# A change to a kernel

A Trainium2 kernel in raw Bass. Each change is traced through the code before it is run; then its result is given, and at the end why.

## The inputs

From the reference program:

~~~python
D_MODEL = 1024
BATCH = 1
SEQ = 512
DEPTH = 2
N_MIXERS = 2
N_NSA_LAYERS = (DEPTH + 1) // 2
N_FOX_LAYERS = DEPTH // 2
HEAD_DIM = 64
N_HEADS = D_MODEL // HEAD_DIM
HQ = N_HEADS * HEAD_DIM
NSA_GROUPS = 4
NSA_REP = N_HEADS // NSA_GROUPS
NSA_KV = NSA_GROUPS * HEAD_DIM
CMP_LEN = 32
CMP_STRIDE = 16
SEL_LEN = 64
N_SEL = 16
WINDOW = 512
PHI_HIDDEN = 256
Q_CHUNK = 64
N_BRANCH = 3
NSA_PROJ = HQ + 6 * NSA_KV + N_BRANCH * N_HEADS
FORCE_SCORE = 1e4
FOX_BLOCK = 128
FOX_PROJ = 3 * HQ + N_HEADS
D_FF = 2816
CONV_WIDTH = 3
ROPE_THETA = 10000.0
ALPHA = (2 * DEPTH) ** 0.25
BETA = (8 * DEPTH) ** -0.25
LN_EPS = 1e-5
kernel_name = "nsa_fox_interleaved_deepnorm_convffn"
_drawn_inputs = setup_inputs
def setup_inputs(seed: int = 0) -> dict:
    key = jax.random.key(seed)
    ks = jax.random.split(key, 24)
    nrm = jax.random.normal
    f32 = jnp.float32
    NA, NF = N_NSA_LAYERS, N_FOX_LAYERS
    return {
        "x": nrm(ks[0], (BATCH, SEQ, D_MODEL), f32),
        "nsa_w_in": nrm(ks[1], (NA, D_MODEL, NSA_PROJ), f32) * D_MODEL ** -0.5,
        "nsa_b_gate": nrm(ks[2], (NA, N_BRANCH * N_HEADS), f32) * 0.1,
        "nsa_pe": nrm(ks[3], (NA, CMP_LEN, HEAD_DIM), f32) * 0.1,
        "nsa_phik_w1": nrm(ks[4], (NA, CMP_LEN * HEAD_DIM, PHI_HIDDEN), f32) * (CMP_LEN * HEAD_DIM) ** -0.5,
        "nsa_phik_b1": nrm(ks[5], (NA, PHI_HIDDEN), f32) * 0.02,
        "nsa_phik_w2": nrm(ks[6], (NA, PHI_HIDDEN, HEAD_DIM), f32) * PHI_HIDDEN ** -0.5,
        "nsa_phiv_w1": nrm(ks[7], (NA, CMP_LEN * HEAD_DIM, PHI_HIDDEN), f32) * (CMP_LEN * HEAD_DIM) ** -0.5,
        "nsa_phiv_b1": nrm(ks[8], (NA, PHI_HIDDEN), f32) * 0.02,
        "nsa_phiv_w2": nrm(ks[9], (NA, PHI_HIDDEN, HEAD_DIM), f32) * PHI_HIDDEN ** -0.5,
        "nsa_w_o": nrm(ks[10], (NA, HQ, D_MODEL), f32) * HQ ** -0.5 * BETA,
        "fox_w_in": nrm(ks[11], (NF, D_MODEL, FOX_PROJ), f32) * D_MODEL ** -0.5,
        "fox_b_f": jax.random.uniform(ks[12], (NF, N_HEADS), f32, 1.0, 5.0),
        "fox_w_o": nrm(ks[13], (NF, HQ, D_MODEL), f32) * HQ ** -0.5 * BETA,
        "ffn_w_up": nrm(ks[14], (DEPTH, D_MODEL, 2 * D_FF), f32) * D_MODEL ** -0.5,
        "ffn_conv_w": nrm(ks[15], (DEPTH, CONV_WIDTH, 2 * D_FF), f32) * CONV_WIDTH ** -0.5,
        "ffn_conv_b": nrm(ks[16], (DEPTH, 2 * D_FF), f32) * 0.02,
        "ffn_w_down": nrm(ks[17], (DEPTH, D_FF, D_MODEL), f32) * D_FF ** -0.5 * BETA,
        "ln1_g": 1.0 + nrm(ks[18], (DEPTH, D_MODEL), f32) * 0.02,
        "ln1_b": nrm(ks[19], (DEPTH, D_MODEL), f32) * 0.02,
        "ln2_g": 1.0 + nrm(ks[20], (DEPTH, D_MODEL), f32) * 0.02,
        "ln2_b": nrm(ks[21], (DEPTH, D_MODEL), f32) * 0.02,
    }
def setup_inputs(seed=0):
    import zlib
    import numpy as np
    out = dict(_drawn_inputs(seed))
    spreads = {}
    factors = {'nsa_b_gate': 8.0,
     'nsa_pe': 5.609,
     'nsa_phik_w1': 2.995,
     'nsa_phik_b1': 58.251,
     'nsa_phik_w2': 2.926,
     'nsa_phiv_b1': 8.0,
     'ffn_conv_b': 6.115}
    for name, (base, spread) in spreads.items():
        noise = np.random.default_rng([zlib.crc32(name.encode()), seed]).standard_normal(out[name].shape)
        drawn = base * np.exp(spread * noise) if base else spread * noise
        out[name] = __import__('jax').numpy.asarray(drawn.astype(out[name].dtype))
    for name, factor in factors.items():
        out[name] = (out[name] * factor).astype(out[name].dtype)
    return out
~~~

## The kernel

This version passes the check below. Parts that the changes do not touch are left out, as marked.

~~~python
from contextlib import ExitStack
import concourse.bass as bass
from concourse import mybir
F32 = mybir.dt.float32
F32R = mybir.dt.float32r
BF16 = mybir.dt.bfloat16
ALU = mybir.AluOpType
ACT = mybir.ActivationFunctionType
AX = mybir.AxisListType
P = 128
D, SEQ, DEPTH = 1024, 512, 2
HD = 64
HEADS = D // HD
GROUPS, REP = 4, 4
KV = GROUPS * HD
CMP_LEN, CMP_STRIDE, PHI = 32, 16, 256
NCMP = (SEQ - CMP_LEN) // CMP_STRIDE + 1
NG = 3 * HEADS
FF = 2816
FB = FF // P
KB = D // P
QT = SEQ // P
LP = CMP_LEN // 2
ALPHA = (2 * DEPTH) ** 0.25
EPS = 1e-5
SCALE = HD ** -0.5
NEG = -1e30
FLOOR = -1e28
R = 3
C_NSA = 0
C_WO0 = C_NSA + 4 + 4 * GROUPS
C_UP0 = C_WO0 + KB
C_DN0 = C_UP0 + 2 * FB
C_FOX = C_DN0 + 3 * KB
C_WO1 = C_FOX + 3 * KB
C_UP1 = C_WO1 + KB
C_DN1 = C_UP1 + 2 * FB
C_END = C_DN1 + 3 * KB
DN_BLOCKS = (8, 8, FB - 16)
# ... lines 40 to 46 stand in the diff
def build_trunk(nc, t, out):
    with ExitStack() as ctx:
        def sb(name, shape, dt=F32):
            return ctx.enter_context(nc.sbuf_tensor(name, shape, dt))
        def sem(name):
            return ctx.enter_context(nc.semaphore(name))
        xh = sb("xh", [P, KB, SEQ], F32R)
        xl = sb("xl", [P, KB, SEQ], F32R)
        raw = sb("raw", [P, R, KB, P])
        wh = sb("wh", [P, R, KB, P], F32R)
        wl = sb("wl", [P, R, KB, P], F32R)
        work = sb("work", [P, 5 * SEQ])
# ... lines 59 to 62 left out
        onesd = sb("onesd", [P, P])
# ... lines 64 to 71 left out
        eps = sb("eps", [P, 1])
# ... lines 73 to 85 left out
        ps = ctx.enter_context(nc.psum_tensor("ps", [P, 8, 512], F32))
# ... lines 87 to 105 left out
        prologue, nsa, fox, (onat,), (gh, gl) = overlay(
# ... lines 107 to 115 left out
            [("gh", [P, FB, SEQ], F32R), ("gl", [P, FB, SEQ], F32R)])
        w1k, w1v, _, kc2, kp, wg_raw, wg_h, wg_l = prologue
        oh, ol = nsa[0:2]
        qh, ql, ka, kb, vh, vl, qf = ([nsa[2 + n], nsa[9 + n]] for n in range(7))
        cosT, sinT = nsa[16:18]
        oh2, ol2 = fox[0:2]
        fqh, fql, fkh, fkl, fvh, fvl, biasq, biask = ([fox[2 + n], fox[10 + n]] for n in range(8))
        wf_raw, wf_h, wf_l, fz, fe, fone, fcum = fox[18:25]
        xnat = z[:, :, :].rearrange("p (m a) s -> p m (a s)", m=QT)
        tmpf, rot1, rot2 = (work[:, n * SEQ:(n + 1) * SEQ] for n in range(3))
# ... lines 126 to 134 stand in the diff
        s_wl = sem("w_lo")
        s_wu = sem("w_used")
        s_ld = [sem(f"loaded{n}") for n in range(12)]
        s_cst = sem("consts_ready")
# ... lines 139 to 160 left out
        s_pl = sem("proj_lo")
# ... lines 162 to 172 left out
        s_ol = sem("o_lo")
# ... lines 174 to 184 left out
        s_ct = sem("cmp_probs_turned")
        s_cc = sem("cmp_probs_copied")
        s_fw = sem("forget_w_split")
# ... lines 188 to 193 stand in the diff
        s_c1 = sem("conv_tap1")
        s_c2 = sem("conv_tap0")
        s_gelu = sem("gelu")
# ... lines 197 to 211 stand in the diff
        s_y = sem("affine_dve")
        s_ya = sem("affine_act")
# ... lines 214 to 219 left out
        def _(sp):
# ... lines 221 to 228 left out
            def load(c, slot, src, nk=KB):
                if not isinstance(c, int) or c >= R:
                    sp.wait_ge(s_wl, c - (R - 1))
                sp.dma_start(raw[:, slot, 0:nk, :], src).then_inc(s_raw[slot], 16)
            def cols(w, a):
                return w[:, bass.ds(a, P)].rearrange("(k p) c -> p k c", p=P)
# ... lines 235 to 277 left out
            def load_ffn(l, c_up, c_dn):
# ... lines 279 to 286 left out
                with sp.Fori(0, KB) as i:
                    for r in range(3):
                        nk = DN_BLOCKS[r]
                        src = dn[r * 8 * P:(r * 8 + nk) * P, bass.ds(i * P, P)].rearrange("(k p) c -> p k c", p=P)
                        load(c_dn + 3 * i + r, (c_dn + r) % R, src, nk)
            load_out(C_WO0, t["nsa_w_o"][0])
            load_ffn(0, C_UP0, C_DN0)
            w_fox = t["fox_w_in"][0]
            for r in range(3):
                load(C_FOX + r, (C_FOX + r) % R, cols(w_fox, r * D))
# ... lines 297 to 303 stand in the diff
                if used is not None:
                    sp.wait_ge(s_sc, used)
                sp.dma_start(biasq[par][2:4, :, :].bitcast(F32), t["cum"][0:2, bass.ds(2 * pair, 2), :]).then_inc(s_bl[par], 16)
# ... lines 307 to 314 stand in the diff
                    for r in range(3):
                        load(C_FOX + 3 * pair + r, (C_FOX + r) % R, cols(w_fox, pair * P + r * D))
                    load_rows(pair, par, NSA_UNITS + 8 * (2 * i + par + 1))
            load_out(C_WO1, t["fox_w_o"][0])
            load_ffn(1, C_UP1, C_DN1)
# ... lines 320 to 326 left out
        def _(pool):
# ... lines 328 to 341 left out
            def rope_pool(g, k):
# ... lines 343 to 347 left out
                if n:
                    pool.wait_ge(s_pl, n)
                nc.gpsimd.tensor_tensor(rot1, tmpf if k == 0 else qf[par][:, k - 2, :], cosT[:, :], ALU.mult).then_inc(s_r1, 1)
                pool.wait_ge(s_r1, rn + 1)
                pool.wait_ge(s_r2, rn + 1)
                nc.gpsimd.tensor_tensor(rot1, rot1, rot2, ALU.add).then_inc(s_r3, 1)
                pool.wait_ge(s_ph, n + 1)
                pool.wait_ge(s_r3, rn + 1)
# ... lines 356 to 365 stand in the diff
                    pool.wait_ge(s_y, 8 * n + k + 1)
                    nc.gpsimd.tensor_tensor(xl[:, k, :], z[:, k, :], xh[:, k, :].bitcast(F32), ALU.subtract).then_inc(s_xp, 1)
            for c in range(7):
                lo(c, c % R)
            for n in range(NSA_ITEMS):
# ... lines 371 to 373 left out
            los(NSA_ITEMS + 7, C_UP0 + 3 - (NSA_ITEMS + 7))
            ln_pool(0, False)
            los(C_UP0 + 3, C_DN0 - (C_UP0 + 3))
# ... lines 377 to 382 stand in the diff
            los_down(C_DN1)
            ln_pool(3, True)
        @block.scalar
        def _(act):
# ... lines 387 to 390 left out
            def landed(c):
                return sum(2 if 4 <= x < C_WO0 and (x - 4) % 4 < 2 else 1 for x in range(c + 1) if x % R == c % R)
# ... lines 393 to 397 left out
            def hi_at(base, k, i=0, step=0, nk=KB):
                c = base + k
                n = c // R + 1 + RAW_EXTRA[c % R]
                hi(c + step * i if step else c, c % R, nk, n + (step // R) * i if step else n)
# ... lines 402 to 505 left out
            for g in range(GROUPS):
                for v in range(32):
                    u, w = 32 * g + v, v % 8
                    item = (g, 3) if v < 8 else (g + 1, v // 8 - 1)
                    turned = v < 8 or g < GROUPS - 1
                    for x in ([0, 1, 2] if u == 0 else [v + 2]):
# ... lines 512 to 520 stand in the diff
                        swap_keys(item[0])
# ... lines 522 to 527 stand in the diff
                        item_hi(*item)
                    if g < GROUPS - 1 and w == 4:
# ... lines 530 to 553 stand in the diff
                    act.wait_ge(s_nrm, 8 * n + k + 1)
                    scale, bias = vecs[:, g0 + k:g0 + k + 1], vecs[:, g0 + 16 + k:g0 + 17 + k]
                    if final:
# ... lines 557 to 563 stand in the diff
                    if step:
                        hi_at(ca, 2, i, step)
                    act.wait_ge(s_wu, c + 1)
                    if not isinstance(j, int) or jj > 0:
                        act.wait_ge(s_g, jj)
                    bk = (ca - c_up) % 6
                    nc.scalar.activation(ua, ps[:, bk, :], ACT.Identity, scale=conv[:, l, 2, bass.ds(j, 1)],
                                         bias=conv[:, l, 3, bass.ds(j, 1)]).then_inc(s_c0, 1)
                    act.wait_ge(s_c2, 2 * jj + 1)
                    nc.scalar.activation(ga, ua, ACT.Gelu_apprx_tanh).then_inc(s_gelu, 1)
                    hi_at(ca, 3, i, step)
                    act.wait_ge(s_wu, c + 2)
                    nc.scalar.activation(ub, ps[:, bk + 1, :], ACT.Identity, scale=conv[:, l, 2, bass.ds(FB + j, 1)],
                                         bias=conv[:, l, 3, bass.ds(FB + j, 1)]).then_inc(s_c0, 1)
                    act.wait_ge(s_g, jj + 1)
                    nc.scalar.activation(gh[:, bass.ds(j, 1), :].rearrange("p a s -> p (a s)"), gf, ACT.Copy).then_inc(s_gh, 1)
                pair(0, c_up)
# ... lines 581 to 609 stand in the diff
            def fox_value_copy(c, n_lo, bank=BP):
                act.wait_ge(s_wu, c + 1)
                act.wait_ge(s_pl, n_lo)
                nc.scalar.activation(tmpf, ps[:, bank, :], ACT.Copy).then_inc(s_pf, 1)
            fox_value_copy(C_FOX + 2, NSA_ITEMS, BT + 1)
            act.wait_ge(s_px, NSA_ITEMS + 1)
            nc.scalar.activation(fvh[0][:, :, :], ps[:, BX, :].rearrange("p (m c) -> p m c", m=QT), ACT.Copy).then_inc(s_ph, 1)
            def fox_value_hi(par, nv, used):
                act.wait_ge(s_px, nv)
                act.wait_ge(s_pv, used)
                nc.scalar.activation(fvh[par][:, :, :], ps[:, BX, :].rearrange("p (m c) -> p m c", m=QT), ACT.Copy).then_inc(s_ph, 1)
            def fox_stages(pair, p0, i, step, first=False, more=True):
                par = p0 % 2
                U = NSA_UNITS + 8 * pair
                for v in range(8):
# ... lines 625 to 635 left out
                    if more and v in (1, 4):
# ... lines 637 to 639 left out
                        nc.scalar.activation(fqh[1 - par][:, :] if r == 0 else fkh[1 - par][:, :], ps[:, (BP, BX)[r], :], ACT.Copy,
                                             scale=SCALE if r == 0 else 1.0).then_inc(s_ph, 1)
                    if more and v in (0, 2, 5):
                        hi_at(C_FOX, 3 * (p0 + 1) + (0, 2, 5).index(v) + 2, i, 3 * step)
# ... lines 644 to 646 left out
            fox_stages(0, 0, 0, 0, first=True)
            with act.Fori(0, 3) as i:
                for r in range(2):
# ... lines 650 to 658 stand in the diff
                    act.wait_ge(s_yt, 4 * half + m + 1)
                    nc.scalar.activation(onat[:, m, half * 512:(half + 1) * 512], ps[:, 2 * m + half, :], ACT.Copy).then_inc(s_yc, 1)
        @block.tensor
        def _(pe):
            def mm3(o, ah, al, bh, bl, start, stop):
                nc.tensor.matmul(o, ah, bh, start=start, stop=False)
                nc.tensor.matmul(o, ah, bl, start=False, stop=False)
                return nc.tensor.matmul(o, al, bh, start=False, stop=stop)
            pe.wait_ge(s_ld[0], 16)
            for k in range(KB):
                for m in range(QT):
                    if k == 0:
                        pe.wait_ge(s_xn[m], 16)
                    last = nc.tensor.transpose(ps[:, k, m * P:(m + 1) * P], xnat[:, m, k * P:(k + 1) * P], ident[:, :])
                last.then_inc(s_xt, 1)
            def chunk(c, slot, bank, srch, srcl, k0=0, nk=KB, first=True, final=True):
                pe.wait_ge(s_wl, c + 1)
                for k in range(nk):
                    last = mm3(ps[:, bank, :], wh[:, slot, k, :], wl[:, slot, k, :], srch[:, k0 + k, :], srcl[:, k0 + k, :],
                               first and k == 0, final and k == nk - 1)
                last.then_inc(s_wu, 1)
            def kstep(c, slot, k, bank=BP):
                if k == 0:
                    pe.wait_ge(s_wl, c + 1)
                last = mm3(ps[:, bank, :], wh[:, slot, k, :], wl[:, slot, k, :], xh[:, k, :], xl[:, k, :], k == 0, k == KB - 1)
                if k == KB - 1:
                    last.then_inc(s_wu, 1)
# ... lines 686 to 797 left out
            def cmp_turn(H):
                pe.wait_ge(s_cp, H + 1)
                for i in range(QT):
                    last = nc.tensor.transpose(ps[0:NCMP, BX, i * P:(i + 1) * P], csm[:, i, :], ident[:, :])
                last.then_inc(s_ct, 1)
# ... lines 803 to 809 left out
            def pv(u, loc, bank, v_h, v_l, start, stop):
# ... lines 811 to 813 left out
                for kt in range(i + 1):
                    last = mm3(o, v_h[:, kt, :], v_l[:, kt, :], pth[:, b, kt * P:(kt + 1) * P], ptl[:, b, kt * P:(kt + 1) * P],
                               start and kt == 0, stop and kt == i)
                last.then_inc(s_pv, 1)
            def nsa_pv(u):
                g, v = u // 32, u % 32
                h, i, br = v // 8, v % 8 // 2, v % 2
                H = 4 * g + h
                bank = BO + H % 2
                if v % 8 == 0:
                    if H >= 2:
                        pe.wait_ge(s_ol, H - 1)
                    pe.wait_ge(s_cc, H + 1)
                if br == 0:
# ... lines 828 to 834 stand in the diff
            pe.wait_ge(s_vc, 4)
            pe.wait_ge(s_ge, 4)
            nsa_scores(0)
            nsa_scores(1)
# ... lines 839 to 846 stand in the diff
                        nsa_scores(u + 2)
                    if g < GROUPS - 1:
                        n = 4 * (g + 1) + v // 8
                        if v % 8 == 0:
# ... lines 851 to 881 stand in the diff
                    for r in range(2):
                        slot = (c_up + r) % R
                        last = mm3(ps[:, r, :], wh[:, slot, k, :], wl[:, slot, k, :], xh[:, k, :], xl[:, k, :], k == 0, k == KB - 1)
                last.then_inc(s_wu, 2)
                with pe.Fori(0, (FB - 1) // 3) as i:
                    for r in range(3):
# ... lines 888 to 905 stand in the diff
                last = mm3(ps[0:HEADS, BT, :], wf_h[:, k, :], wf_l[:, k, :], xh[:, k, :], xl[:, k, :], k == 0, k == KB - 1)
                if k == KB - 1:
                    last.then_inc(s_fp, 1)
                kstep(C_FOX, C_FOX % R, k)
                kstep(C_FOX + 1, (C_FOX + 1) % R, k, BX)
            def value_turn(n):
                pe.wait_ge(s_pf, n)
                for m in range(QT):
                    last = nc.tensor.transpose(ps[:, BX, m * P:(m + 1) * P], tmpf[:, m * P:(m + 1) * P], ident[:, :])
                last.then_inc(s_px, 1)
# ... lines 916 to 930 left out
            def fox_pv(u, v, par, pair):
                h, i = v // 4, v % 4
                if i == 0:
                    pe.wait_ge(s_ol, HEADS + 2 * pair + h - 1)
                if v == 0:
                    pe.wait_ge(s_pl, NSA_ITEMS + 3 * pair + 3)
                cs = slice(h * HD, (h + 1) * HD)
                pv(u, (v, i), BO + h, fvh[par][:, :, cs], fvl[par][:, :, cs], True, True)
            def fox_stages(pair, par, rows_next, first=False, more=True):
                U = NSA_UNITS + 8 * pair
                for v in range(8):
                    if v + 2 < 8:
                        fox_scores(U + v + 2, v + 2, par, pair, None)
                    elif more:
# ... lines 945 to 950 stand in the diff
                            if k == 0 and not r:
                                pe.wait_ge(s_pf, NSA_ITEMS + pair + 1)
                            kstep(C_FOX + 3 * (pair + 1) + r, (C_FOX + r) % R, k, (BP, BX, BP)[r])
                    turn(U + v, (v, v % 4))
                    if v == 0 and not first:
                        pe.wait_ge(s_pl, NSA_ITEMS + 3 * pair)
                        value_turn(NSA_ITEMS + pair + 1)
                    if v:
# ... lines 959 to 964 stand in the diff
            with pe.Fori(0, 3) as i:
                for r in range(2):
# ... lines 967 to 976 stand in the diff
                else:
                    pe.wait_ge(s_ya, k + 1 - k // 3)
                for m in range(QT):
                    last = nc.tensor.transpose(ps[:, 2 * m + k // 4, k % 4 * P:(k % 4 + 1) * P], z[:, k, m * P:(m + 1) * P], ident[:, :])
                    if k % 4 == 3:
# ... lines 982 to 988 stand in the diff
                dve.wait_ge(s_xh, k + 1)
                nc.vector.tensor_tensor(xl[:, k, :], ps[:, k, :], xh[:, k, :].bitcast(F32), ALU.subtract).then_inc(s_x, 1)
            dve.wait_ge(s_gw, 1)
            nc.vector.tensor_tensor(wg_l[:, :, :], wg_raw[:, :, :], wg_h[:, :, :].bitcast(F32), ALU.subtract).then_inc(s_gw, 1)
            def cmp_blocks(src):
                dve.wait_ge(s_vc, 2)
                if src:
                    dve.wait_ge(s_hid, 1)
                for g in range(GROUPS):
                    if g % 2 == 0:
                        dve.wait_ge(s_kc, 2 * src + g // 2 + 1)
# ... lines 1000 to 1099 left out
            for g in range(GROUPS):
                for v in range(32):
                    u, w = 32 * g + v, v % 8
                    H = u // 8
# ... lines 1104 to 1123 left out
                    if w == 7 and following:
                        cmp_scale(H + 1)
# ... lines 1126 to 1173 stand in the diff
                            affine(k - 1)
                        continue
# ... lines 1176 to 1178 left out
                    if k - 2 in XL_DVE:
                        dve.wait_ge(s_y, 8 * n + k - 1)
                        nc.vector.tensor_tensor(xl[:, k - 2, :], z[:, k - 2, :], xh[:, k - 2, :].bitcast(F32), ALU.subtract).then_inc(s_x, 1)
            def ffn_dve(l, c_up, c_dn, n):
# ... lines 1183 to 1189 left out
                def pair(j, bank):
                    jj = FB * l + j
                    taps(ua, j, j, bank, 2 * jj)
                    taps(ub, j, FB + j, bank + 1, 2 * jj + 1)
                    dve.wait_ge(s_gelu, jj + 1)
                    dve.wait_ge(s_c2, 2 * jj + 2)
                    nc.vector.tensor_tensor(gf, ga, ub, ALU.mult).then_inc(s_g, 1)
                    dve.wait_ge(s_gh, jj + 1)
                    sel = lambda a: a[:, bass.ds(j, 1), :].rearrange("p a s -> p (a s)")
                    nc.vector.tensor_tensor(sel(gl), gf, sel(gh).bitcast(F32), ALU.subtract).then_inc(s_gl, 1)
                pair(0, 0)
# ... lines 1201 to 1211 stand in the diff
            ln_dve(1, False)
            def fox_lo(par, r, n):
                dve.wait_ge(s_ph, n + 1)
                if r == 0:
                    nc.vector.scalar_tensor_tensor(out=fql[par][:, :], in0=ps[:, BP, :], scalar=SCALE, in1=fqh[par][:, :].bitcast(F32),
                                                   op0=ALU.mult, op1=ALU.subtract).then_inc(s_pl, 1)
                elif r == 1:
                    nc.vector.tensor_tensor(fkl[par][:, :], ps[:, BX, :], fkh[par][:, :].bitcast(F32), ALU.subtract).then_inc(s_pl, 1)
                else:
                    nc.vector.tensor_tensor(fvl[par][:, :, :], ps[:, BX, :].rearrange("p (m c) -> p m c", m=QT), fvh[par][:, :, :].bitcast(F32),
                                            ALU.subtract).then_inc(s_pl, 1)
            hs = slice(0, HEADS)
            dve.wait_ge(s_fp, 1)
            nc.vector.tensor_scalar(fz[hs, :], ps[hs, BT, :], bf[:, 0:1], None, ALU.add).then_inc(s_fd, 1)
            dve.wait_ge(s_fa, 2)
# ... lines 1227 to 1242 stand in the diff
            unit_max(NSA_UNITS + 1, (1, 1))
            unit_scale(NSA_UNITS, (0, 0), False)
            def fox_stages(pair, par, first=False, more=True):
# ... lines 1246 to 1312 left out
~~~

## The check

Each version is built for the chip and then run in the instruction-level simulator with its race detector on. The run must end, and the outputs must be finite and agree with the reference within bounds. A version can fail by a data race, a semaphore race, a deadlock, NaN or inf, wrong values, a read of memory that it has not written, or a refusal by the build. The simulator fills memory that was never written with NaN and refuses most reads of bytes that still belong to an earlier tile. The race detector takes semaphore waits and drains, with what follows from them, as order. Queue order serves between TensorE's matmuls and transposes, except in the row-tile case below; on another engine it does not order a compute instruction's write after an earlier compute instruction's read, whatever the distance. It also counts as data races, when nothing orders them, two engines on one PSUM bank and 32-partition quadrant, reads included; two matmuls from different row tiles of one tiling mode into one bank and quadrant; and two Pool instructions in which different Q7 cores both read or both write the same 16 partitions, the cores being counted from each operand's start partition. A wait on an engine's compute instruction covers its earlier compute instructions. Most reads of SBUF or PSUM bytes last written under another tensor's name are refused, padding included.

## Change 1, to the kernel above

~~~diff
--- before.py
+++ after.py
@@ -40,7 +40,7 @@
 NSA_UNITS = HEADS * QT * 2
 FOX_UNITS = HEADS * QT
 NSA_ITEMS = 4 * GROUPS
-Z0 = 8
+NSHIFT = 5
 FOX_STEPS = [(0, 4), (4, 8), (8, 11), (11, 14), (14, 16), (16, 18), (18, 21), (21, 24)]
 XL_DVE = (4, 7)
 XL_POOL = tuple(k for k in range(KB) if k not in XL_DVE)
@@ -126,9 +126,9 @@
         pct = work[:, 3 * SEQ:5 * SEQ].rearrange("p (a s) -> p a s", a=2)
         ua, ub, ga, gf = (work[:, n * SEQ:(n + 1) * SEQ] for n in range(4))
         zsum = work[:, 4 * SEQ:5 * SEQ]
-        sq = work[:, 0:4 * SEQ].rearrange("p (a s) -> p a s", a=4)
-        std = zsum
-        rstd = work[:, 1 * SEQ:2 * SEQ]
+        sq = work[:, 0:2 * SEQ].rearrange("p (a s) -> p a s", a=2)
+        sqsum, shift = (work[:, n * SEQ:(n + 1) * SEQ] for n in (2, 3))
+        rstd, std, var, delta = work[:, 0:SEQ], sqsum, shift, zsum
         BP, BX, BS, BT, BO = 0, 1, 2, 4, 6
         s_raw = [sem(f"raw_landed{n}") for n in range(R)]
         s_wh = sem("w_hi")
@@ -188,6 +188,7 @@
         s_fp = sem("forget_products")
         s_fa = sem("forget_act_steps")
         s_fd = sem("forget_dve_steps")
+        s_fm = sem("forget_ones")
         s_cd = sem("cum_stored")
         s_bl = [sem(f"cum_rows{p}") for p in range(2)]
         s_c0 = sem("conv_tap2")
@@ -197,15 +198,23 @@
         s_g = sem("gated")
         s_gh = sem("gated_hi")
         s_gl = sem("gated_lo")
-        s_zs0 = sem("zsum_cleared")
-        s_z1 = sem("z_first")
-        s_z2 = sem("z_second")
+        s_za = sem("z_from_lo")
+        s_zb = sem("z_from_x")
+        s_z1 = sem("z_whole")
         s_zs = sem("z_summed")
-        s_mean = sem("mean")
-        s_cent = sem("centred")
+        s_m1 = sem("shift_product")
+        s_shift = sem("shift")
+        s_cent = sem("shifted")
         s_sq = sem("squared")
-        s_sp = sem("squares_paired")
-        s_var = sem("variance")
+        s_acc = sem("squares_summed")
+        s_pa = sem("squares_product")
+        s_m2 = sem("delta_products")
+        s_e = sem("mean_square")
+        s_dl = sem("delta_copied")
+        s_d2 = sem("delta_squared")
+        s_vr = sem("variance")
+        s_sub = sem("centred_dve")
+        s_subp = sem("centred_pool")
         s_std = sem("std")
         s_rstd = sem("rstd")
         s_nrm = sem("normed")
@@ -297,7 +306,10 @@
             sp.wait_ge(s_wu, C_FOX)
             sp.dma_start(wf_raw[:, :, :], w_fox[:, 3 * D:3 * D + HEADS].rearrange("(k p) c -> p k c", p=P)).then_inc(s_ld[6], 16)
             sp.dma_start(bf[:, :], t["fox_b_f"].rearrange("a h -> h a")).then_inc(s_ld[6], 16)
-            sp.wait_ge(s_fd, 12)
+            for r in range(3):
+                load(C_FOX + 3 + r, (C_FOX + r) % R, cols(w_fox, P + r * D))
+            sp.wait_ge(s_fd, 7)
+            sp.wait_ge(s_fm, 5)
             sp.dma_start(t["cum"].rearrange("r h s -> h r s"), cstack[0:HEADS, :, :].bitcast(F32)).then_inc(s_cd, 16)
             sp.wait_ge(s_cd, 16)
             def load_rows(pair, par, used):
@@ -307,8 +319,6 @@
                 sp.dma_start(biask[par][0:2, :, :].bitcast(F32), t["cum"][2:4, bass.ds(2 * pair, 2), :]).then_inc(s_bl[par], 16)
             load_rows(0, 0, None)
             load_rows(1, 1, None)
-            for r in range(3):
-                load(C_FOX + 3 + r, (C_FOX + r) % R, cols(w_fox, P + r * D))
             with sp.Fori(0, 3) as i:
                 for par in range(2):
                     pair = 2 * i + par + 2
@@ -356,10 +366,11 @@
                 dh, dl = (ka[par][:, 0, :], ka[par][:, 1, :]) if k == 0 else (qh[par][:, k - 2, :], ql[par][:, k - 2, :])
                 nc.gpsimd.tensor_tensor(dl, rot1, dh.bitcast(F32), ALU.subtract).then_inc(s_pl, 1)
             def ln_pool(n, final):
-                for m in range(KB // 2):
-                    pool.wait_ge(s_sq, 8 * n + 2 * m + 2)
-                    a = 2 * (m % 2)
-                    nc.gpsimd.tensor_tensor(sq[:, a, :], sq[:, a, :], sq[:, a + 1, :], ALU.add).then_inc(s_sp, 1)
+                pool.wait_ge(s_dl, n + 1)
+                for k in range(NSHIFT, KB):
+                    pool.wait_ge(s_cent, 8 * n + k + 1)
+                    pool.wait_ge(s_sq, 8 * n + k + 1)
+                    nc.gpsimd.tensor_tensor(z[:, k, :], z[:, k, :], delta, ALU.subtract).then_inc(s_subp, 1)
                 if final:
                     return
                 for k in XL_POOL:
@@ -377,6 +388,8 @@
             los_down(C_DN0)
             los(C_FOX, 3)
             ln_pool(1, False)
+            for ones in (fone[:, :], *(b[par][0:4, :, :].bitcast(F32) for par in range(2) for b in (biasq, biask))):
+                nc.gpsimd.memset(ones, 1.0).then_inc(s_fm, 1)
             los(C_FOX + 3, C_UP1 + 3 - (C_FOX + 3))
             ln_pool(2, False)
             los(C_UP1 + 3, C_DN1 - (C_UP1 + 3))
@@ -512,9 +525,6 @@
                         uu = 32 * g + x
                         if uu < NSA_UNITS:
                             unit_exp(uu, (uu, uu % 8 // 2))
-                    if w == 0:
-                        act.wait_ge(s_ct, u // 8 + 1)
-                        nc.scalar.activation(pct[0:NCMP, u // 8 % 2, :], ps[0:NCMP, BX, :], ACT.Copy).then_inc(s_cc, 1)
                     if w == 6 and u + 2 < NSA_UNITS:
                         cmp_exp(u // 8 + 1)
                     if w == 5 and turned and item[1] == 0:
@@ -522,6 +532,9 @@
                     if g < GROUPS - 1 and w == 7:
                         item_copy(g + 1, v // 8)
                     unit_hi(u, (u, w // 2))
+                    if w == 0:
+                        act.wait_ge(s_ct, u // 8 + 1)
+                        nc.scalar.activation(pct[0:NCMP, u // 8 % 2, :], ps[0:NCMP, BX, :], ACT.Copy).then_inc(s_cc, 1)
                     if w == 1 and u > 8:
                         head_hi(u - 1, (u // 8 - 1) % 2, (u // 8 - 1) % 2, (u // 8 - 1) // 2)
                     if turned and w == (2 if item[1] == 1 else 3):
@@ -530,24 +543,38 @@
                         c = 4 + 4 * (g + 1) + v // 8
                         hi(c + 2, (c + 2) % R)
             head_hi(NSA_UNITS, 1, 1, KB - 1)
-            def out_act(c0):
+            def shift_act(n):
+                act.wait_ge(s_m1, n + 1)
+                nc.scalar.activation(shift, ps[:, 6, :], ACT.Copy, scale=KB / NSHIFT).then_inc(s_shift, 1)
+            def square(n, k):
+                act.wait_ge(s_cent, 8 * n + k + 1)
+                if k >= 2:
+                    act.wait_ge(s_acc, 6 * n + max(k - 2, 1))
+                nc.scalar.activation(sq[:, k % 2, :], z[:, k, :], ACT.Square).then_inc(s_sq, 1)
+            def out_act(c0, n):
                 with act.Fori(0, 2) as i:
                     for r in range(3):
                         hi_at(c0, r + 2, i, 3)
-                for j in range(6, KB + 1):
-                    hi_at(c0, j + 2)
+                shift_act(n)
+                for k in range(4):
+                    square(n, k)
+                hi_at(c0, 8)
+                square(n, 4)
+                square(n, 5)
+                hi_at(c0, 9)
+                square(n, 6)
+                hi_at(c0, 10)
+                square(n, 7)
             def ln_act(n, final):
                 g0 = (n // 2) * 8 + (0 if n % 2 == 0 else 32)
-                for k in range(KB):
-                    act.wait_ge(s_cent, 8 * n + k + 1)
-                    if k >= 4:
-                        act.wait_ge(s_var, 4 * n + k // 2 - 1)
-                    nc.scalar.activation(sq[:, k % 4, :], z[:, k, :], ACT.Square).then_inc(s_sq, 1)
+                act.wait_ge(s_m2, 3 * n + 3)
+                nc.scalar.activation(delta, ps[:, 5, :], ACT.Copy).then_inc(s_dl, 1)
+                nc.scalar.activation(var, ps[:, 5, :], ACT.Square).then_inc(s_d2, 1)
+                act.wait_ge(s_vr, n + 1)
+                nc.scalar.activation(std, var, ACT.Sqrt, bias=eps[:, 0:1]).then_inc(s_std, 1)
                 if n == 1:
                     act.wait_ge(s_ld[6], 64)
                     nc.scalar.activation(wf_h[:, :, :], wf_raw[:, :, :], ACT.Copy).then_inc(s_fw, 1)
-                act.wait_ge(s_var, 4 * n + KB // 2)
-                nc.scalar.activation(std, ps[:, 7, :], ACT.Sqrt, bias=eps[:, 0:1]).then_inc(s_std, 1)
                 for k in range(KB):
                     if final and k in (3, 6):
                         continue
@@ -557,7 +584,7 @@
                         nc.scalar.activation(z[:, k, :], z[:, k, :], ACT.Identity, scale=scale, bias=bias).then_inc(s_ya, 1)
                     else:
                         nc.scalar.activation(xh[:, k, :], z[:, k, :], ACT.Identity, scale=scale, bias=bias).then_inc(s_xh, 1)
-            def ffn_act(l, c_up, c_dn):
+            def ffn_act(l, c_up, c_dn, n):
                 def pair(j, ca, i=0, step=0):
                     c = ca + step * i
                     jj = FB * l + j
@@ -581,29 +608,47 @@
                 with act.Fori(0, (FB - 1) // 3) as i:
                     for r in range(3):
                         pair(1 + 3 * i + r, c_up + 2 + 2 * r, i, 6)
-                with act.Fori(0, KB - 1) as i:
+                def dn_hi(j, r, i=0, step=0):
+                    if j < KB - 1 or r == 0:
+                        hi_at(c_dn + 3 * j, r + 2, i, step, DN_BLOCKS[(r + 2) % 3])
+                    elif l == 0:
+                        hi_at(c_dn + 3 * KB, r - 1)
+                with act.Fori(0, KB - 3) as i:
                     for r in range(3):
-                        hi_at(c_dn, r + 2, i, 3, DN_BLOCKS[(r + 2) % 3])
-                hi_at(c_dn + 3 * (KB - 1), 2, nk=DN_BLOCKS[2])
+                        dn_hi(0, r, i, 3)
+                dn_hi(5, 0)
+                shift_act(n)
+                for k in range(4):
+                    square(n, k)
+                dn_hi(5, 1)
+                square(n, 4)
+                dn_hi(5, 2)
+                dn_hi(6, 0)
+                square(n, 5)
+                dn_hi(6, 1)
+                dn_hi(6, 2)
+                dn_hi(7, 0)
+                square(n, 6)
+                dn_hi(7, 1)
+                dn_hi(7, 2)
                 if l == 0:
-                    hi_at(c_dn + 3 * KB, 0)
-                    hi_at(c_dn + 3 * KB, 1)
                     hi_at(c_dn + 3 * KB, 2)
-            out_act(C_WO0)
+                square(n, 7)
+            out_act(C_WO0, 0)
             ln_act(0, False)
-            ffn_act(0, C_UP0, C_DN0)
+            ffn_act(0, C_UP0, C_DN0, 1)
             ln_act(1, False)
-            act.wait_ge(s_fd, 6)
+            act.wait_ge(s_fd, 1)
             nc.scalar.activation(fe[0:HEADS, :], fz[0:HEADS, :], ACT.Abs).then_inc(s_fa, 1)
             act.wait_ge(s_fa, 1)
             nc.scalar.activation(fe[0:HEADS, :], fe[0:HEADS, :], ACT.Exp, scale=-1.0).then_inc(s_fa, 1)
             act.wait_ge(s_wu, C_FOX + 1)
             nc.scalar.activation(fqh[0][:, :], ps[:, BP, :], ACT.Copy, scale=SCALE).then_inc(s_ph, 1)
-            act.wait_ge(s_fd, 7)
+            act.wait_ge(s_fd, 2)
             nc.scalar.activation(fe[0:HEADS, :], fe[0:HEADS, :], ACT.Ln).then_inc(s_fa, 1)
             act.wait_ge(s_wu, C_FOX + 2)
             nc.scalar.activation(fkh[0][:, :], ps[:, BX, :], ACT.Copy).then_inc(s_ph, 1)
-            act.wait_ge(s_fd, 9)
+            act.wait_ge(s_fd, 4)
             nc.scalar.activation(cstack[0:HEADS, 0, :], fcum[0:HEADS, :], ACT.Copy).then_inc(s_fa, 1)
             hi_at(C_FOX, 3)
             hi_at(C_FOX, 4)
@@ -650,9 +695,9 @@
                     fox_stages(1 + r + 2 * i, 1 + r, i, 2)
             fox_stages(7, 7, 0, 0, more=False)
             head_hi(NSA_UNITS + FOX_UNITS, 1, 1, KB - 1, oh2)
-            out_act(C_WO1)
+            out_act(C_WO1, 2)
             ln_act(2, False)
-            ffn_act(1, C_UP1, C_DN1)
+            ffn_act(1, C_UP1, C_DN1, 3)
             ln_act(3, True)
             for half in range(2):
                 for m in range(0, QT, 2):
@@ -828,7 +873,7 @@
                     nc.tensor.matmul(ps[0:HD, bank, i * P:(i + 1) * P], vcd[:, g, :], pct[0:NCMP, H % 2, i * P:(i + 1) * P], start=True, stop=False)
                 cs = slice(br * HD, (br + 1) * HD)
                 pv(u, (u, i), bank, vh[g % 2][:, :, cs], vl[g % 2][:, :, cs], False, br == 1)
-            pe.wait_ge(s_cst, 2)
+            pe.wait_ge(s_cst, 3)
             pe.wait_ge(s_cmpr, 2)
             cmp_scores(0)
             item_steps(3)
@@ -839,8 +884,6 @@
             for g in range(GROUPS):
                 for v in range(32):
                     u = 32 * g + v
-                    if v % 8 == 0:
-                        cmp_turn(u // 8)
                     if v % 8 == 4 and u + 4 < NSA_UNITS:
                         cmp_scores(u // 8 + 1)
                     if u + 2 < NSA_UNITS:
@@ -851,31 +894,50 @@
                             pe.wait_ge(s_pf, n)
                         kstep(4 + n, (4 + n) % R, v % 8)
                     turn(u, (u, v % 8 // 2))
+                    if v % 8 == 0:
+                        cmp_turn(u // 8)
                     if u:
                         nsa_pv(u - 1)
                     if v % 8 == 1 and (g < GROUPS - 1 or v == 1):
                         pe.wait_ge(s_cc, u // 8 + 1)
                         item_turn(*((g + 1, v // 8 - 1) if v > 1 else (g, 3)))
             nsa_pv(NSA_UNITS - 1)
-            def out_pe(c0, heads, zb, oh, ol):
-                pe.wait_ge(s_ol, heads)
-                def one(j, ca, i, step):
-                    bank = (ca - c0) % 3
-                    pe.wait_ge(s_z1, zb + j - 2)
-                    chunk(ca + step * i if step else ca, ca % R, bank, oh, ol)
-                with pe.Fori(0, 2) as i:
-                    for r in range(3):
-                        one(3 * i + r, c0 + r, i, 3)
-                for j in range(6, KB):
-                    one(j, c0 + j, 0, 0)
+            def mean_matmul(bank, src, start, stop, done):
+                nc.tensor.matmul(ps[:, bank, :], onesd[:, :], src, start=start, stop=stop).then_inc(done, 1)
+            def ln_step(n, j, kk):
+                if (j, kk) == (NSHIFT, 3):
+                    pe.wait_ge(s_zs, 4 * (n + 1))
+                    mean_matmul(6, zsum, True, True, s_m1)
+                if (j, kk) == (KB - 1, 1):
+                    pe.wait_ge(s_cent, 8 * n + 6)
+                    mean_matmul(5, z[:, 5, :], True, False, s_m2)
+                if (j, kk) == (KB - 1, 6):
+                    pe.wait_ge(s_cent, 8 * n + 7)
+                    mean_matmul(5, z[:, 6, :], False, False, s_m2)
+                    pe.wait_ge(s_acc, 6 * (n + 1))
+                    mean_matmul(7, sqsum, True, False, s_pa)
             def ln_pe(n):
+                pe.wait_ge(s_cent, 8 * (n + 1))
+                mean_matmul(5, z[:, 7, :], False, True, s_m2)
+                pe.wait_ge(s_sq, 8 * (n + 1))
+                mean_matmul(7, sq[:, 1, :], False, True, s_e)
+            def out_pe(c0, heads, n, oh, ol):
+                pe.wait_ge(s_ol, heads - 2)
                 pe.wait_ge(s_ld[2], 16)
-                pe.wait_ge(s_zs, 8 * (n + 1))
-                nc.tensor.matmul(ps[:, 6, :], onesd[:, :], zsum, start=True, stop=True).then_inc(s_mean, 1)
-                for m in range(KB // 2):
-                    pe.wait_ge(s_sp, 4 * n + m + 1)
-                    nc.tensor.matmul(ps[:, 7, :], onesd[:, :], sq[:, 2 * (m % 2), :], start=(m == 0), stop=(m == KB // 2 - 1)).then_inc(s_var, 1)
-            def ffn_pe(l, c_up, c_dn, fresh, zb):
+                for j in range(KB):
+                    c, bank = c0 + j, j % 3
+                    if j >= 3:
+                        pe.wait_ge(s_z1, 8 * n + j - 2)
+                    pe.wait_ge(s_wl, c + 1)
+                    for k in range(KB):
+                        if j == 0 and k == KB - 1:
+                            pe.wait_ge(s_ol, heads)
+                        last = mm3(ps[:, bank, :], wh[:, c % R, k, :], wl[:, c % R, k, :], oh[:, k, :], ol[:, k, :], k == 0, k == KB - 1)
+                        if k == KB - 1:
+                            last.then_inc(s_wu, 1)
+                        ln_step(n, j, k)
+                ln_pe(n)
+            def ffn_pe(l, c_up, c_dn, fresh, n):
                 pe.wait_ge(s_wl, c_up + 2)
                 for k in range(KB):
                     x_fresh(fresh, k)
@@ -888,18 +950,30 @@
                         for b in range(2):
                             c = c_up + 2 + 2 * r + b
                             chunk(c + 6 * i, c % R, (c - c_up) % 6, xh, xl)
-                pe.wait_ge(s_gl, FB * (l + 1))
-                with pe.Fori(0, KB // 2) as i:
+                def down(j, i=0, first=False, bank=0):
+                    if not first:
+                        pe.wait_ge(s_z1, 8 * n + j + i - 1)
+                    for r in range(3):
+                        c = c_dn + 3 * j + r
+                        if first:
+                            pe.wait_ge(s_gl, FB * l + 8 * r + DN_BLOCKS[r])
+                        pe.wait_ge(s_wl, c + 3 * i + 1)
+                        for k in range(DN_BLOCKS[r]):
+                            kk = 8 * r + k
+                            last = mm3(ps[:, bank, :], wh[:, c % R, k, :], wl[:, c % R, k, :], gh[:, kk, :], gl[:, kk, :], kk == 0, kk == FB - 1)
+                            if k == DN_BLOCKS[r] - 1:
+                                last.then_inc(s_wu, 1)
+                            if isinstance(i, int):
+                                ln_step(n, j, kk)
+                down(0, first=True)
+                with pe.Fori(0, 2) as i:
                     for q in range(2):
-                        for r in range(3):
-                            c = c_dn + 3 * q + r
-                            if r == 0:
-                                pe.wait_ge(s_z1, zb + 2 * i + q - 1)
-                            chunk(c + 6 * i, c % R, q, gh, gl, k0=8 * r, nk=DN_BLOCKS[r], first=r == 0, final=r == 2)
-            out_pe(C_WO0, HEADS, Z0, oh, ol)
-            ln_pe(0)
-            ffn_pe(0, C_UP0, C_DN0, 1, Z0 + 8)
-            ln_pe(1)
+                        down(1 + q, 2 * i, bank=1 - q)
+                for j in range(5, KB):
+                    down(j, bank=j % 2)
+                ln_pe(n)
+            out_pe(C_WO0, HEADS, 0, oh, ol)
+            ffn_pe(0, C_UP0, C_DN0, 1, 1)
             pe.wait_ge(s_fw, 2)
             for k in range(KB):
                 x_fresh(2, k)
@@ -945,6 +1019,8 @@
                         fox_scores(U + v + 2, v - 6, 1 - par, pair + 1, rows_next)
                     if more:
                         for s in range(*FOX_STEPS[v]):
+                            if first and s < KB:
+                                continue
                             r, k = s // KB, s % KB
                             if k == 0 and r:
                                 pe.wait_ge(s_pl, NSA_ITEMS + 3 * (pair + 1) + r - 1)
@@ -959,6 +1035,9 @@
                         fox_pv(U + v - 1, v - 1, par, pair)
                     elif not first:
                         fox_pv(U - 1, 7, 1 - par, pair - 1)
+            pe.wait_ge(s_pl, NSA_ITEMS + 1)
+            for k in range(KB):
+                kstep(C_FOX + 3, C_FOX % R, k)
             fox_scores(NSA_UNITS, 0, 0, 0, 32)
             fox_scores(NSA_UNITS + 1, 1, 0, 0, None)
             fox_stages(0, 0, 32, first=True)
@@ -967,10 +1046,8 @@
                     fox_stages(1 + r + 2 * i, (1 + r) % 2, 32 * (2 + i))
             fox_stages(7, 1, None, more=False)
             fox_pv(NSA_UNITS + FOX_UNITS - 1, 7, 1, 7)
-            out_pe(C_WO1, 2 * HEADS, Z0 + 16, oh2, ol2)
-            ln_pe(2)
-            ffn_pe(1, C_UP1, C_DN1, 3, Z0 + 24)
-            ln_pe(3)
+            out_pe(C_WO1, 2 * HEADS, 2, oh2, ol2)
+            ffn_pe(1, C_UP1, C_DN1, 3, 3)
             for k in range(KB):
                 if k in (3, 6):
                     pe.wait_ge(s_y, 3 * KB + k // 3)
@@ -982,7 +1059,7 @@
                         last.then_inc(s_yt, 1)
         @block.vector
         def _(dve):
-            nc.vector.memset(eps[:, :], EPS).then_inc(s_z1, Z0)
+            nc.vector.memset(eps[:, :], EPS).then_inc(s_cst, 1)
             dve.wait_ge(s_ld[0], 16)
             nc.vector.tensor_copy(identb[:, :], ident[:, :]).then_inc(s_cst, 1)
             for k in range(KB):
@@ -1126,48 +1203,78 @@
                     if w == 1 and u > 8:
                         head_lo(H, (H - 1) % 2, (H - 1) % 2, (H - 1) // 2)
             head_lo(HEADS, 1, 1, KB - 1)
-            def z_one(c, j, bank, zn):
-                xs = lambda a: a[:, bass.ds(j, 1), :].rearrange("p a s -> p (a s)")
-                dve.wait_ge(s_wu, c + 1)
-                nc.vector.scalar_tensor_tensor(out=xs(z), in0=xs(xh).bitcast(F32), scalar=ALPHA, in1=ps[:, bank, :],
-                                               op0=ALU.mult, op1=ALU.add).then_inc(s_z1, 1)
-                dve.wait_ge(s_z1, Z0 + zn + 1)
-                nc.vector.scalar_tensor_tensor(out=xs(z), in0=xs(xl).bitcast(F32), scalar=ALPHA, in1=xs(z),
-                                               op0=ALU.mult, op1=ALU.add).then_inc(s_z2, 1)
-                dve.wait_ge(s_z2, zn + 1)
-                nc.vector.tensor_tensor(zsum, zsum, xs(z), ALU.add).then_inc(s_zs, 1)
+            def z_sum(n, j):
+                dve.wait_ge(s_z1, 8 * n + j + 1)
+                if j > 1:
+                    dve.wait_ge(s_zs, 4 * n + j - 1)
+                nc.vector.tensor_tensor(zsum, z[:, 0, :] if j == 1 else zsum, z[:, j, :], ALU.add).then_inc(s_zs, 1)
+            def square_sum(n, k):
+                dve.wait_ge(s_sq, 8 * n + k + 1)
+                if k > 1:
+                    dve.wait_ge(s_acc, 6 * n + k - 1)
+                nc.vector.tensor_tensor(sqsum, sq[:, 0, :] if k == 1 else sqsum, sq[:, k % 2, :], ALU.add).then_inc(s_acc, 1)
+            def statistics(n, whole):
+                dve.wait_ge(s_shift, n + 1)
+                for k in range(KB):
+                    if k >= 3:
+                        square_sum(n, k - 2)
+                    if k == KB - 1:
+                        square_sum(n, k - 1)
+                    if k >= NSHIFT:
+                        whole(k)
+                        dve.wait_ge(s_z1, 8 * n + k + 1)
+                    nc.vector.tensor_tensor(z[:, k, :], z[:, k, :], shift, ALU.subtract).then_inc(s_cent, 1)
             def out_dve(c0, n):
-                nc.vector.memset(zsum, 0.0).then_inc(s_zs0, 1)
-                dve.wait_ge(s_zs0, n + 1)
-                with dve.Fori(0, 2) as i:
-                    for r in range(3):
-                        z_one(c0 + 3 * i + r, 3 * i + r, r, 8 * n + 3 * i + r)
-                for j in range(6, KB):
-                    z_one(c0 + j, j, j % 3, 8 * n + j)
-            def forget_setup():
-                nc.vector.memset(fone[:, :], 1.0).then_inc(s_fd, 1)
-                for par in range(2):
-                    nc.vector.memset(biasq[par][0:4, :, :].bitcast(F32), 1.0).then_inc(s_fd, 1)
-                    nc.vector.memset(biask[par][0:4, :, :].bitcast(F32), 1.0).then_inc(s_fd, 1)
-                dve.wait_ge(s_fw, 1)
-                nc.vector.tensor_tensor(wf_l[:, :, :], wf_raw[:, :, :], wf_h[:, :, :].bitcast(F32), ALU.subtract).then_inc(s_fw, 1)
+                def from_x(j):
+                    nc.vector.tensor_scalar(z[:, j, :], xl[:, j, :].bitcast(F32), ALPHA, None, ALU.mult).then_inc(s_za, 1)
+                    dve.wait_ge(s_za, 4 * n + j + 1)
+                    nc.vector.scalar_tensor_tensor(out=z[:, j, :], in0=xh[:, j, :].bitcast(F32), scalar=ALPHA, in1=z[:, j, :],
+                                                   op0=ALU.mult, op1=ALU.add).then_inc(s_zb, 1)
+                def whole(j):
+                    dve.wait_ge(s_wu, c0 + j + 1)
+                    dve.wait_ge(s_zb, 4 * n + j + 1)
+                    nc.vector.tensor_tensor(z[:, j, :], z[:, j, :], ps[:, j % 3, :], ALU.add).then_inc(s_z1, 1)
+                for j in range(3):
+                    from_x(j)
+                for j in range(NSHIFT):
+                    whole(j)
+                    if j:
+                        z_sum(n, j)
+                    if j < NSHIFT - 1:
+                        from_x(3 + j)
+                from_x(KB - 1)
+                statistics(n, whole)
             def ln_dve(n, final):
                 g0 = (n // 2) * 8 + (0 if n % 2 == 0 else 32)
-                dve.wait_ge(s_mean, n + 1)
-                for k in range(KB):
-                    nc.vector.tensor_tensor(z[:, k, :], z[:, k, :], ps[:, 6, :], ALU.subtract).then_inc(s_cent, 1)
-                if n == 1:
-                    forget_setup()
+                def less_delta(k):
+                    dve.wait_ge(s_sq, 8 * n + k + 1)
+                    nc.vector.tensor_tensor(z[:, k, :], z[:, k, :], delta, ALU.subtract).then_inc(s_sub, 1)
+                dve.wait_ge(s_cent, 8 * (n + 1))
+                dve.wait_ge(s_dl, n + 1)
+                less_delta(0)
+                dve.wait_ge(s_d2, n + 1)
+                dve.wait_ge(s_e, n + 1)
+                nc.vector.tensor_tensor(var, ps[:, 7, :], var, ALU.subtract).then_inc(s_vr, 1)
+                less_delta(1)
+                less_delta(2)
                 dve.wait_ge(s_std, n + 1)
                 nc.vector.reciprocal(rstd, std).then_inc(s_rstd, 1)
                 dve.wait_ge(s_rstd, n + 1)
-                dve.wait_ge(s_cent, 8 * (n + 1))
                 def affine(k):
                     nc.vector.tensor_scalar(z[:, k, :], z[:, k, :], vecs[:, g0 + k:g0 + k + 1], vecs[:, g0 + 16 + k:g0 + 17 + k],
                                             ALU.mult, ALU.add).then_inc(s_y, 1)
                 for k in range(KB + 2):
                     if k < KB:
+                        if k < NSHIFT:
+                            dve.wait_ge(s_sub, NSHIFT * n + k + 1)
+                        else:
+                            dve.wait_ge(s_subp, (KB - NSHIFT) * n + k - NSHIFT + 1)
                         nc.vector.tensor_tensor(z[:, k, :], z[:, k, :], rstd, ALU.mult).then_inc(s_nrm, 1)
+                    if n == 1 and k == 0:
+                        dve.wait_ge(s_fw, 1)
+                        nc.vector.tensor_tensor(wf_l[:, :, :], wf_raw[:, :, :], wf_h[:, :, :].bitcast(F32), ALU.subtract).then_inc(s_fw, 1)
+                    if 3 <= k + 3 < NSHIFT:
+                        less_delta(k + 3)
                     if final:
                         if k - 1 in (3, 6):
                             dve.wait_ge(s_nrm, 8 * n + k)
@@ -1201,11 +1308,15 @@
                 with dve.Fori(0, (FB - 1) // 3) as i:
                     for r in range(3):
                         pair(1 + 3 * i + r, (2 + 2 * r) % 6)
-                nc.vector.memset(zsum, 0.0).then_inc(s_zs0, 1)
-                dve.wait_ge(s_zs0, n + 1)
-                with dve.Fori(0, KB // 2) as i:
-                    for q in range(2):
-                        z_one(c_dn + 6 * i + 3 * q + 2, 2 * i + q, q, 8 * n + 2 * i + q)
+                def whole(j, bank):
+                    dve.wait_ge(s_wu, c_dn + 3 * j + 3)
+                    nc.vector.scalar_tensor_tensor(out=z[:, j, :], in0=z[:, j, :], scalar=ALPHA, in1=ps[:, bank, :],
+                                                   op0=ALU.mult, op1=ALU.add).then_inc(s_z1, 1)
+                for j in range(NSHIFT):
+                    whole(j, j % 2)
+                    if j:
+                        z_sum(n, j)
+                statistics(n, lambda j: whole(j, j % 2))
             out_dve(C_WO0, 0)
             ln_dve(0, False)
             ffn_dve(0, C_UP0, C_DN0, 1)
@@ -1227,16 +1338,17 @@
             nc.vector.tensor_scalar(fe[hs, :], fe[hs, :], 1.0, None, ALU.add).then_inc(s_fd, 1)
             fox_lo(0, 0, NSA_ITEMS)
             dve.wait_ge(s_fa, 3)
-            dve.wait_ge(s_fd, 7)
+            dve.wait_ge(s_fd, 2)
             nc.vector.scalar_tensor_tensor(out=fz[hs, :], in0=fz[hs, :], scalar=0.0, in1=fe[hs, :], op0=ALU.min, op1=ALU.subtract).then_inc(s_fd, 1)
-            dve.wait_ge(s_fd, 8)
+            dve.wait_ge(s_fd, 3)
+            dve.wait_ge(s_fm, 1)
             nc.vector.tensor_tensor_scan(fcum[hs, :], fone[hs, :], fz[hs, :], 0.0, ALU.mult, ALU.add).then_inc(s_fd, 1)
             fox_lo(0, 1, NSA_ITEMS + 1)
             dve.wait_ge(s_fa, 4)
-            dve.wait_ge(s_fd, 9)
+            dve.wait_ge(s_fd, 4)
             nc.vector.tensor_tensor(cstack[hs, 1, :], fcum[hs, :], cstack[hs, 0, :].bitcast(F32), ALU.subtract).then_inc(s_fd, 1)
             nc.vector.tensor_scalar(cstack[hs, 2, :], cstack[hs, 0, :].bitcast(F32), -1.0, None, ALU.mult).then_inc(s_fd, 1)
-            dve.wait_ge(s_fd, 10)
+            dve.wait_ge(s_fd, 5)
             nc.vector.tensor_scalar(cstack[hs, 3, :], cstack[hs, 1, :].bitcast(F32), -1.0, None, ALU.mult).then_inc(s_fd, 1)
             fox_lo(0, 2, NSA_ITEMS + 2)
             unit_max(NSA_UNITS, (0, 0))
~~~

### Trace

1. The diff in order.
- Constants: `Z0` goes, `NSHIFT = 5` comes.
- `work` views: `sq` shrinks to blocks 0 and 1; `sqsum`/`std` are block 2, `shift`/`var` block 3, `zsum`/`delta` block 4, `rstd` block 0.
- Semaphores: `s_fm` comes for the forget memsets; `s_za`, `s_zb`, `s_m1` and others replace part of the old layer-norm set.
- SP: three FOX loads move up; the `cum` store waits on `s_fd` 7 and `s_fm` 5.
- Pool: `ln_pool` subtracts `delta` from `z` blocks 5 to 7; five memsets of `fone`, `biasq`, `biask` arrive.
- ACT: the `pct` copy moves after `unit_hi`; squares move into the projections; `ln_act` gets a new variance.
- PE: `cmp_turn` moves after `turn`; statistics matmuls go to banks 5, 6, 7; `out_pe` waits `heads - 2`; `down` replaces the down loop; one FOX kstep group moves out.
- DVE: `eps` counts on `s_cst`; `z` is built in new steps; `s_fd` numbers drop by 5.

2. Forget counts. Five memsets left `s_fd`, so 12 becomes 7, 6 becomes 1 and 9 becomes 4; `s_fm` rises to 5 on Pool alone. The scan waits `s_fm` 1 for `fone`, the store waits 5, and `load_rows` follows the store, so the rows land after the ones. The memsets follow `ln_pool(1)`, which waits `s_cent` 16; that follows the last layer-0 down chunk.

3. Arithmetic. `zsum` sums five blocks; `onesd` appears to carry 1/1024 and `scale=KB / NSHIFT` turns this into the mean of 640 values. After the shift those five blocks sum to zero, so `delta` needs blocks 5, 6, 7 only. `sqsum` (0 to 6) plus `sq[:, 1]` (7) gives the mean square, and `delta` squared is subtracted. The mathematics is right.

4. Is `sq` overwritten early? Square 2 waits `s_acc` 6n+1, when `square_sum(1)` has read both slots. Square 3 waits 6n+1 too. Square 4 waits 6n+2 (slot 0 held square 2) and square 7 waits 6n+5 (slot 1 held square 5). `rstd` overwrites slot 0 after `s_e`, which follows PE's `s_acc` 6(n+1). Closed.

5. Do PE, ACT and DVE cycle in `out_pe`? At (5,3) PE waits `s_zs` 4(n+1), from whole(4), chunk 4 done. ACT does squares 0 to 3 with `s_cent` 4 and `s_acc` 6n+1, which DVE gives at k = 3. `hi_at(c0, 8)` needs chunk 5, already past (5,3). At (7,6) PE waits `s_acc` 6(n+1); `square_sum(6)` sits before `whole(7)` and needs square 6, behind `hi_at(c0, 9)`, which needs chunk 6. No cycle.

6. `from_x`: eight calls per n, n being 0 and 2, so `4 * n + j + 1` fits. `s_z1` gains 8 in each of four layers, with no offset now that `eps` has left it.

7. `out_pe` begins with `s_ol` at `heads - 2`, reading `oh` blocks 0 to 6 only, and asks for `heads` at k = 7. Bank 0 is the target, while the unfinished heads use banks 6 and 7. Banks 1 and 2 come after `heads`. Closed.

8. Now `down(0, first=True)`, with `bank=0`. The removed line is `pe.wait_ge(s_gl, FB * (l + 1))`, before every down matmul. In its place, for r = 0: `s_gl` at FB*l + 8, and `s_wl` at c_dn + 1. Question: who last used bank 0, and have they finished?

9. Up chunks use bank `(c - c_up) % 6`. With l = 0, the last loop trip is i = 6, r = 2: pair j = 21, chunks c_up+42 and c_up+43, banks 0 and 1. ACT agrees: base `c_up + 6`, `bk = 0`. DVE agrees: `(2 + 2 * r) % 6 = 0`. So pair 21 is read out of bank 0 by ACT in `nc.scalar.activation(ua, ps[:, bk, :], ...)`, and its bank is passed to DVE's `taps`.

10. Does `s_wl >= c_dn + 1` imply those reads? The split of chunk c_dn = c_up+44 begins with ACT's `hi_at(ca, 2, i, step)`, where ca + 6i = c_up+42. In pair 21 that line comes before `act.wait_ge(s_wu, c + 1)` and before the `ua` activation. Pool's low half follows that high half, not the activation. Thus the count can be met before ACT reads bank 0.

11. Does that pattern protect other banks? In the up loop, chunk c's high half is issued in pair j-1, after ACT finished pair j-2, whose `s_g` wait covers the conv reads; bank reuse reaches back to pair j-3. For down chunk 0 the reuse reaches back to pair 21 itself, the very pair whose reads follow the split. The margin is gone.

12. Does `s_gl >= 8` help? It is met when pair 7 is gated, thirteen pairs before the end. `s_wu` is PE's own count. `first=True` skips `s_z1`. The next waits, `s_gl` 16 and the `s_wl` of c_dn+1, come only after eight blocks have been written into bank 0 with start at kk = 0.

13. So PE may follow chunk c_up+43 directly with down's first matmul into bank 0 on all four quadrants, with nothing ordering it after ACT's read of bank 0. The Trainium skill's PSUM page states that TensorE writing a bank and quadrant another engine reads is a collision, and the hardware does not arbitrate. The check counts an unordered pair whatever the timing. The hidden bodies of `lo` and `taps` do not alter this if `lo` waits only for the high half, as the ACT read stands after the printed `hi_at`. Both layers share the code.

14. Remaining places. `down(1)` writes bank 1 after the r = 2 wait `s_gl` 22, so it is covered. Overwriting `z` in `whole` follows `s_wu`, which follows `x_fresh`. `kstep(C_FOX + 3, ...)` waits `s_pl` NSA_ITEMS + 1 for bank 0. `pe.wait_ge(s_cst, 3)` matches the added `eps` increment.

15. Weighing: arithmetic, counts and liveness hold. The early start of the down projection loses the order between pair 21's reads of bank 0 and the first down matmul; layer 0 meets it first. The forecast is a data race on that PSUM bank.

Verdict before the run: it fails with a data race (chance of passing: 9 in 100).

### Result

The version failed with a data race.

~~~text
PsumBankConflict: PSUM bank conflict (core 0): PE WRITE(ps) and the earlier Activation READ(ps) both use PSUM bank 0, partitions 0-31, and nothing orders them: the earlier instruction is Activation instruction #555 and engine PE is only synchronized with Activation instructions through #554.
Prior Instruction I-2268 : ACT Activation out=[dt.float32@work_set:[[2560, 128], [1, 512]]] in=[dt.float32@ps_set:[[4096, 128], [1, 512]], dt.float32@conv_set:R[Activation_tmp_2260][[352, 128], [1, 1]], dt.float32@conv_set:R[Activation_tmp_2266][[352, 128], [1, 1]], 0] func=ActivationFunctionType.Identity  update:S[conv_tap2]++1
Current Instruction I-7124 :  PE Matmult wait:S[w_lo]>=73 out=[dt.float32@ps_set:[[4096, 128], [1, 512]]] in=[dt.float32r@gh_set:[[11264, 128], [1, 512]], dt.float32r@wh_set:[[3072, 128], [1, 128]]] start_tensor_calc=True stop_tensor_calc=False tile_size=(128, 128) tile_position=(0, 0) 
~~~

## Trying a fix

Step 13 found it: the PE write waiting `w_lo` 73, which is C_DN0 + 1, is `down(0, first=True)`; Activation #555 is pair 21's `ua` read. Bank 2, last read by pair 19, keeps the early start; another full `s_gl` wait would not.

~~~diff
--- before.py
+++ after.py
@@ -966,5 +966,5 @@
                             if isinstance(i, int):
                                 ln_step(n, j, kk)
-                down(0, first=True)
+                down(0, first=True, bank=2)
                 with pe.Fori(0, 2) as i:
                     for q in range(2):
@@ -1314,5 +1314,5 @@
                                                    op0=ALU.mult, op1=ALU.add).then_inc(s_z1, 1)
                 for j in range(NSHIFT):
-                    whole(j, j % 2)
+                    whole(j, j % 2 if j else 2)
                     if j:
                         z_sum(n, j)
~~~

ACT splits chunk `c_dn` after pair 20's `s_g` wait, so the `s_wl` wait orders pair 19's ACT and DVE reads of bank 2 before the write. Banks 0 and 1 follow `s_gl` 22. DVE reads block 0 from bank 2, and later `s_z1` waits cover that read. No count changes. The remaining risk is a hidden fault in the later forget-gate or second-layer code. Chance of passing: 84 in 100.

The patched version passed the check.

The pass confirms that bank 2 ends the reported conflict; the patched version was not run on a chip. The patch cures the fault: it adds no wait and keeps the whole change, including the early start. The link from ACT's split to `s_wl`, on which the forecast and the patch rest, runs through left-out lines; the report, which has PE synchronized with Activation only through #554, just before #555, agrees with it. By the same argument bank 3, also last used by pair 19, should serve, but it was not run. The two hunks were tested only together, as they need each other.

## Why change 1 failed

The check's rule decides: two engines on one PSUM bank and quadrant must be ordered, reads included; the Trainium skill's PSUM page agrees. In the kernel before the change, the full wait `pe.wait_ge(s_gl, FB * (l + 1))` protected bank 0.

By the PSUM page, accesses that overlapped would raise a collision error and could give wrong data on a chip; this was not run.

The trace in hindsight. The forecast was right, and by the true cause. Steps 9 to 13 decided it.

Step 12 is false in one count: "thirteen pairs before the end". Pairs 8 to 21 follow pair 7, which is fourteen; the conclusion stands.

Step 3's "appears to carry 1/1024" is a guess on an unseen fill. Step 5 on the chunks that `hi_at` needs, step 10 on Pool's low half and step 14 on `x_fresh` rest on left-out lines. The patched version's pass supports, for the simulator, what steps 2 to 7 conclude on arithmetic, slot reuse and liveness, since the patch changes only the bank of the first down block.

To carry over. When a full wait before a phase is split into earlier partial waits, check, for each PSUM bank written before the full count is reached, which earlier accesses by other engines the remaining waits cover. A count that stems from an instruction issued before a read, such as a weight split, does not cover that read.
